# A change to a kernel

A Trainium2 kernel in raw Bass. Each change is traced through the code before it is run; then its result is given, and at the end why.

## The inputs

From the reference program:

~~~python
D_MODEL = 1024
BATCH = 1
SEQ = 256
DEPTH = 2
CHUNK = 64
N_MIXERS = 2
N_CONV_LAYERS = (DEPTH + 1) // 2
N_MLA_LAYERS = DEPTH // 2
D_FF = 2816
FFN_RES_WEIGHT = 0.5
CONV_WIDTH = 31
N_HEADS = 8
QK_NOPE = 128
QK_ROPE = 64
V_HEAD = 128
Q_LORA = 512
KV_LORA = 256
ROPE_THETA = 10000.0
Q_BLOCK = 128
RMS_EPS = 1e-6
POS_OFFSET_MAX = 65536
DEPTH_2 = 1
GRID_W = 64
CTX_LEN = 256
HG_HEADS = 4
HG_DK = 128
HG_DV = 128
HG_KEY = HG_HEADS * HG_DK
HG_VAL = HG_HEADS * HG_DV
HG_CHUNK = 64
ATT_HEADS = 8
ATT_KV_HEADS = 2
ATT_HEAD_DIM = 64
ATT_GROUPS = ATT_HEADS // ATT_KV_HEADS
ATT_Q = ATT_HEADS * ATT_HEAD_DIM
ATT_KV = ATT_KV_HEADS * ATT_HEAD_DIM
ROPE_AXIS_DIM = ATT_HEAD_DIM // 2
N_EXPERTS = 16
EC_CAPACITY_FACTOR = 2
EXPERT_FF = 1024
IN_SPLITS = (HG_KEY, HG_KEY, HG_KEY, HG_VAL, HG_VAL, ATT_Q, ATT_KV, ATT_KV, D_MODEL, D_MODEL)
IN_COLS = 3 * HG_KEY + 2 * HG_VAL + ATT_Q + 2 * ATT_KV + 2 * D_MODEL
N_MOD = 6
NORM_EPS = 1e-6
_drawn_inputs = setup_inputs
def setup_inputs(seed=0):
    out = dict(first_inputs(seed))
    for name, value in second_inputs(seed + 1).items():
        if name != "x":
            out[name + "_2"] = value
    return out
def setup_inputs(seed=0):
    import zlib
    import numpy as np
    out = dict(_drawn_inputs(seed))
    spreads = {}
    factors = {'ffn_norm1': 4.048,
     'mix_norm': 3.57,
     'ffn_norm2': 4.658,
     'conv_norm': 3.602,
     'mla_q_norm': 8.0,
     'mla_kv_norm': 8.0,
     'ctx_2': 4.542,
     'b_mod_2': 3.941,
     'norm2_g_2': 3.02,
     'hg_norm_g_2': 4.694,
     'q_norm_g_2': 8.0,
     'k_norm_g_2': 8.0}
    for name, (base, spread) in spreads.items():
        noise = np.random.default_rng([zlib.crc32(name.encode()), seed]).standard_normal(out[name].shape)
        drawn = base * np.exp(spread * noise) if base else spread * noise
        out[name] = __import__('jax').numpy.asarray(drawn.astype(out[name].dtype))
    for name, factor in factors.items():
        out[name] = (out[name] * factor).astype(out[name].dtype)
    return out
~~~

## The kernel

This version passes the check below. Parts that the changes do not touch are left out, as marked.

~~~python
from contextlib import ExitStack
import numpy as np
import concourse.bass as bass
from concourse import mybir
F32 = mybir.dt.float32
F32R = mybir.dt.float32r
I32 = mybir.dt.int32
U8 = mybir.dt.uint8
BF16 = mybir.dt.bfloat16
ALU = mybir.AluOpType
ACT = mybir.ActivationFunctionType
AX_X = mybir.AxisListType.X
# ... lines 13 to 15 left out
T = 256
TT = T // P
FF = 2816
# ... lines 19 to 21 left out
FF_CHUNK = 256
FF_STEPS = FF // FF_CHUNK
# ... lines 24 to 26 left out
UKV_KEYS, UKV_VALUES, ROPE_BANK = 2, ((4, 0), (4, 7)), 5
# ... lines 28 to 35 left out
EXPERTS, CAP, EFF = 16, 32, 1024
# ... lines 37 to 39 left out
STREAM = [("ffn0", 33), ("pw1", 8), ("mod_conv", 4), ("pw2", 1), ("mod_more", 4), ("pw2_end", 3), ("mod_gap", 2),
# ... lines 41 to 43 left out
FIRST = {}
_at = 0
for _name, _n in STREAM:
    FIRST[_name] = _at
# ... lines 48 to 54 left out
SPLIT = ("ffn0", "pw1", "pw2", "pw2_end", "ffn1", "ffn2", "ffn3")
# ... lines 56 to 63 left out
X_PIECES = {"ffn0": 4, "pw1": 4, "pw2": 4, "ffn1": 4, "ffn2": 4, "mla": 4, "mla_q": 1, "mla_kv": 1, "ffn3": 4,
            "merged": 4}
X_BEFORE = {name: sum(list(X_PIECES.values())[:i]) for i, name in enumerate(X_PIECES)}
NORMS = ("ffn0", "conv_in", "conv_out", "context", "ffn1", "ffn2", "mla", "mla_q", "mla_kv", "ffn3", "tokens", "final1")
NORM = {name: i + 1 for i, name in enumerate(NORMS)}
SQ_PIECES = {name: 4 if name in ("conv_out", "tokens") else 0 if name == "final1" else 1 for name in NORMS}
SQ_ALL = sum(SQ_PIECES.values())
SQ_BEFORE = {name: sum(SQ_PIECES[m] for m in NORMS[:i]) for i, name in enumerate(NORMS)}
# ... lines 72 to 155 left out
def build(nc, x, positions, ffn_norm1, ffn1_w1, ffn1_w3, ffn1_w2, mix_norm, ffn_norm2, ffn2_w1, ffn2_w3, ffn2_w2,
# ... lines 157 to 168 left out
    with ExitStack() as ctx:
# ... lines 170 to 172 left out
        def sem(name):
            if name not in sems:
                sems[name] = ctx.enter_context(nc.semaphore(name))
            return sems[name]
        ps = ctx.enter_context(nc.psum_tensor("banks", [P, 8, 512], F32))
# ... lines 178 to 191 left out
        squares = sb("squares", [P, KD, 2 * T])
# ... lines 193 to 241 left out
        x_split = split_tensor("x_split", [P, 2, KD, T], ROWS_AT)
# ... lines 243 to 279 left out
        def tap_room(j):
            if j in (2, 3):
                room = arena[:, ARENA - 2048 + 1024 * (j - 2):ARENA - 2048 + 1024 * (j - 1)]
            elif j in (4, 5):
                return squares[:, 4 * (j - 4):4 * (j - 4) + 4, T:2 * T]
# ... lines 285 to 301 left out
        gated_r = nc.alloc_sbuf_tensor_at("gated_r", [P, KD, 256], F32R, offset=gated_at)
        tail_r = split_tensor("tail_r", [P, KD, 256], TAIL_AT)
        mla_x = split_tensor("mla_x", [P, 2, KD, T], 12 * T)
        lat_lo, lat_hi = split_tensor("lat_lo", [P, 6, T], 0), split_tensor("lat_hi", [P, 6, T], 33 * T)
        o_hi, o_lo = squares_r[:, :, 0:T], split_tensor("o_lo", [P, MLA_HEADS, T], 33 * T)
        def mla_room(name, j):
# ... lines 308 to 313 left out
            return gated_r[:, 0:4, :] if (name, j) == ("mla_a", 3) else gated_r[:, :, :]
# ... lines 315 to 343 left out
        x_hi = nc.alloc_sbuf_tensor_at("x_hi", [P, KD, 2 * T], F32R, offset=ring_at + 4 * (4 * SLOT + 16))
        x_rest = nc.alloc_sbuf_tensor_at("x_rest", [P, KD, 2 * T], F32R, offset=xn_at)
        w_rest = nc.alloc_sbuf_tensor_at("w_rest", [P, 4, KD, 256], F32R, offset=ring_at)
        w_gates = split_tensor("w_gates", [P, 2, SLOT], gates_at + 16)
        w_roots = nc.alloc_sbuf_tensor_at("w_roots", [P, KD, P], F32R, offset=roots_at)
# ... lines 349 to 354 stand in the diff
            if s == 19:
                return w_roots[:, :, :] if o == 0 else w_gates[:, 1, 1024:2048].rearrange("p (k c) -> p k c", k=KD)
            return w_hi(s)[:, :, o * P:o * P + P]
        def w_lo_half(s, o):
# ... lines 359 to 365 stand in the diff
        q_lvl = log_f.rearrange("p a t -> p (a t)").rearrange("p (r h t) -> p r h t", r=2, h=HG_HEADS)
        k_lvl = log_b.rearrange("p a t -> p (a t)").rearrange("p (r h t) -> p r h t", r=2, h=HG_HEADS)
# ... lines 368 to 414 left out
        GROUP = 4
# ... lines 416 to 429 left out
        squares_flat = squares[:, :, :].rearrange("p k t -> p (k t)")
# ... lines 431 to 458 left out
        x_banks = banks(0, 4).rearrange("p (k t) -> p k t", t=T)
# ... lines 460 to 477 left out
        PROJ = [("q", 0), ("q", 1), ("ff", 2), ("ff", 3), ("fb", 4), ("fb", 5), ("i", 6), ("i", 7), ("g", 8), ("g", 9),
                ("aq", 10), ("aq", 11), ("ak", 12), ("av", 12)] + [("ga", 13 + i) for i in range(4)] + \
# ... lines 480 to 482 left out
        LATER = 3
        EARLY = len(PROJ) - LATER
        LATER_BANK = (1, 6, 7)
        def proj_bank(step):
            if step >= EARLY:
                return LATER_BANK[step - EARLY]
            return 2 * (step % PAIRS) if step < EARLY - 1 else 5
# ... lines 490 to 492 left out
        def _(sp):
# ... lines 494 to 501 left out
            for half in range(2):
                c = slice(512 * half, 512 * half + 512)
# ... lines 504 to 525 left out
            def ffn(f):
                n0 = FIRST[f"ffn{f}"]
                w1, w3, w2 = w_ffn[f]
                def up(n, w, c, more):
                    wait_free(sp, n, more)
                    src = w.rearrange("(k p) (s c) -> s p k c", p=P, c=FF_CHUNK)[bass.ds(c, 1)]
                    sp.dma_start(slot(n).rearrange("p (k c) -> p k c", k=KD),
                                 src.rearrange("o p k c -> p (o k) c")).then_inc(slot_full[PLACE[n]], 16)
# ... lines 534 to 538 left out
                if f == 0:
                    for half, arrived in ((0, sem("first_half_in")), (1, slot_full[PLACE[n0]])):
                        c = slice(P * half, P * half + P)
                        sp.dma_start(slot(n0).rearrange("p (k c) -> p k c", k=KD)[:, :, c],
                                     w1.rearrange("(k p) c -> p k c", p=P)[:, :, c]).then_inc(arrived, 16)
                else:
                    up(n0, w1, 0, 0)
                up(n0 + 1, w3, 0, 0)
# ... lines 547 to 549 left out
                for c in range(first):
                    n = n0 + 2 + 3 * c
                    up(n, w1, c + 1, 0)
                    if n == SLOTS - 1:
                        small_inputs()
                    up(n + 1, w3, c + 1, 0)
                    down(n + 2, c, 0)
                with sp.Fori(0, (FF_STEPS - 1 - first) // 2) as i:
                    for j in range(first, first + 2):
                        n = n0 + 2 + 3 * j
                        up(n, w1, 2 * i + (1 + j), 6 * i)
                        up(n + 1, w3, 2 * i + (1 + j), 6 * i)
                        down(n + 2, 2 * i + j, 6 * i)
                down(n0 + 32, FF_STEPS - 1, 0)
# ... lines 564 to 632 left out
            sp.wait_ge(sem("hg_normed"), 1)
# ... lines 634 to 675 left out
        def _(pe):
            mm = pe.matmul
            def done(ins):
                ins.then_inc(slot_free, 1)
# ... lines 680 to 707 left out
            def sum_squares(m, k_tiles, n, bank, first=0, weights=None, at=0):
                per = k_tiles // SQ_PIECES[m]
                for i in range(k_tiles):
                    if i % per == 0:
                        pe.wait_ge(sem("squares_ready"), SQ_BEFORE[m] + i // per + 1)
                    w = ones[:, 0:P] if weights is None else weights[:, i:i + 1].to_broadcast([P, P])
                    last = mm(ps[:, bank, 0:n], w, squares[:, first + i, at:at + n],
# ... lines 715 to 720 left out
            def ffn(f):
                n0 = FIRST[f"ffn{f}"]
                steps = FF_STEPS * f
                def norm_sums():
                    pe.wait_ge(sem("squares_added"), f + 1 + f // 3)
                    if f == 3:
                        pe.wait_ge(sem("mod_copied"), MOD_SUM["last"])
                    for k in range(2):
                        last = mm(ps[:, 7, 0:T], ones[:, 0:P], squares[:, k, 0:T], start=(k == 0), stop=(k == 1))
                    last.then_inc(sem("sumsq_ready"), 1)
# ... lines 731 to 734 left out
                def up(n, bank, more, first=False, between=None):
                    for o in range(2):
                        if o == 1 and between is not None:
                            between()
                        wait_split(n, o, more)
                        for k in range(KD):
                            if first and o == 0 and k % 2 == 0:
                                if f > 0:
                                    clear(k // 2)
                                wait_x(f"ffn{f}", k // 2 + 1)
                            last = mm3(ps[:, bank, o * T:o * T + T], n, o, k, lambda part: x_split[:, part, k, :],
                                       start=(k == 0), stop=(k == KD - 1))
                        last.then_inc(half_done, 1)
# ... lines 748 to 757 left out
                        last.then_inc(half_done, 1)
                up(n0, 4, 0, first=True)
# ... lines 760 to 770 stand in the diff
                with pe.Fori(0, FF_STEPS // 2) as i:
                    for j in range(2):
                        n = n0 + 2 + 3 * j
                        b = 4 + (1 + j) % 2
                        up(n, b, 6 * i)
                        up(n + 1, b + 2, 6 * i)
                        down(n + 2, j, 6 * i, 2 * i)
                down(n0 + 32, FF_STEPS - 1, 0, 0, final=True)
            def split_product(n, bank, between=None):
                for o in range(2):
                    if o == 1 and between is not None:
                        between()
# ... lines 783 to 801 left out
            def added_sums(count, bank, at=0):
                pe.wait_ge(sem("conv_added"), count)
                for k in range(2):
                    last = mm(ps[:, bank, 0:T], ones[:, 0:P], squares[:, k, at:at + T], start=(k == 0), stop=(k == 1))
                last.then_inc(sem("sumsq_ready"), 1)
            def conv_sums(first, start=False, stop=False):
                for k in (first, first + 1):
                    last = mm(ps[:, 6, 0:T], ones[:, 0:P], squares[:, k, 0:T], start=(start and k == first),
                              stop=(stop and k == first + 1))
                return last
            def square_product(name, n_slots, src, bank0=0, k_tiles=KD, half_cols=256, halves=None):
                for j in range(n_slots):
# ... lines 814 to 816 left out
                    for o in range(per):
                        tile = j * per + o
                        for k in range(k_tiles):
                            if halves is not None and tile == 0 and k % 4 == 0:
                                pe.wait_ge(sem(halves), k // 4 + 1)
# ... lines 822 to 834 left out
            for j in range(KD):
# ... lines 836 to 840 left out
                else:
                    split_product(n, j % 4, between=(lambda: added_sums(1, 4)) if j == 1 else None)
            def mod_product(pair, cond, bank, first=True, last=True):
                for half in range(2):
                    n = MOD_PAIR[pair] + half
                    wait_full(pe, n)
                    for g in range(4):
                        ins = mm(ps[32 * g:32 * g + 32, bank, :], cond[:, 2 * (pair % 4) + half, :],
                                 slot(n)[:, 512 * g:512 * g + 512], start=(first and half == 0), stop=(last and half == 1))
                    done(ins)
# ... lines 851 to 884 left out
            pe.wait_ge(sem("squares_ready"), SQ_BEFORE["conv_out"] + 4)
            conv_sums(0)
            pe.wait_ge(sem("squares_ready"), SQ_BEFORE["conv_out"] + 5)
# ... lines 888 to 891 left out
            for j in range(4):
                if j == 0:
                    first_product(pw2_slot(j), 0, "pw2", [(0, 0), (1, 0), (0, 1), (1, 1), (2, 0), (2, 1), (3, 0), (3, 1)])
                else:
                    split_product(pw2_slot(j), j, between=(lambda: added_sums(3, 4, at=T)) if j == 1 else None)
# ... lines 897 to 906 left out
            def mla_norm_sums():
                pe.wait_ge(sem("squares_added"), 4)
                for k in range(2):
                    last = mm(ps[:, 4, 0:T], ones[:, 0:P], squares[:, k, 0:T], start=(k == 0), stop=(k == 1))
                last.then_inc(sem("sumsq_ready"), 1)
            mod_product(6, cond_late, 5, last=False)
            for j in range(3):
                hi, lo = mla_room("mla_a", j), mla_place("mla_a", j, ring_r)
                for o in range(2):
                    wait_part("mla_a", j, o)
                    c = slice(o * P, o * P + P)
# ... lines 918 to 1055 left out
            def hg_round(r):
# ... lines 1057 to 1062 left out
                        q = hg_q if r == ROUND_DIAG else q_lvl[:, r % 2]
                        last = mm(ps[:, 6 + s, hd * P:hd * P + P], k_lvl[:, r % 2, hd, s * P:s * P + P],
                                  q[:, hd, t * P:t * P + P], start=True, stop=True)
# ... lines 1066 to 1072 stand in the diff
                if PAIRS <= step < EARLY:
                    pe.wait_ge(sem("proj_taken"), step - PAIRS + 1)
                if step == 0:
# ... lines 1076 to 1087 left out
                if name == "i":
                    wait_rest(s, 1)
                    lo = w_rest[:, PLACE[n], :, :]
                    for t in range(4):
                        for k in range(KD):
                            tokens = slice(t * P, t * P + P)
                            for part, (x_, w_) in enumerate(((x_hi, w_hi(s)), (x_hi, lo), (x_rest, w_hi(s)))):
                                last = mm(ps[:, b + t // 2, (t % 2) * T:(t % 2) * T + T], x_[:, k, tokens], w_[:, k, :],
                                          start=(k == 0 and part == 0), stop=(k == KD - 1 and part == 2))
                    done(last)
                    return
# ... lines 1099 to 1105 stand in the diff
                    for k in range(KD):
                        if step == 1 and o == 0 and k == 4:
                            pe.wait_ge(sem("x_parts"), 4)
                        hi, lo = w_hi_half(s, o)[:, k, :], w_lo_half(s, o)[:, k, :]
                        mm(out_, hi, x_hi[:, k, rows], start=(k == 0), stop=False)
                        mm(out_, hi, x_rest[:, k, rows], start=False, stop=False)
# ... lines 1112 to 1118 stand in the diff
                if step == 1:
                    turn_mod(mod_rows_late[:, 1, :], "final", 7, 0)
                if step == 2:
                    pe.wait_ge(sem("squares_added"), 6)
                    for k in range(2):
                        last = mm(ps[:, 6, 0:T], ones[:, 0:P], squares[:, k, 0:T], start=(k == 0), stop=(k == 1))
# ... lines 1125 to 1131 left out
            pe.wait_ge(sem("proj_taken"), EARLY - 2)
# ... lines 1133 to 1141 left out
            pe.wait_ge(sem("proj_taken"), EARLY)
# ... lines 1143 to 1155 left out
            project(EARLY)
# ... lines 1157 to 1179 left out
            pe.wait_ge(sem("proj_taken"), EARLY + 1)
            for c in range(2):
                last = mm(ps[:, c, :], ones[:, 0:P], o_sq[:, 2 * c:2 * c + 2, :].rearrange("p a t -> p (a t)"),
                          start=True, stop=True)
            last.then_inc(sem("pe_mark"), 1)
# ... lines 1185 to 1191 stand in the diff
                if i >= 2:
                    pe.wait_ge(sem("att_exp"), 2 * (i - 1))
                for half in range(2):
                    rows = slice(64 * half, 64 * half + 64)
# ... lines 1196 to 1198 left out
            def att_turn(i):
                pe.wait_ge(sem("att_p"), i + 1)
                pe.wait_ge(sem("proj_taken"), EARLY + LATER)
# ... lines 1202 to 1207 left out
            def att_values(i):
                pair, t = i // TT, i % TT
                pe.wait_ge(sem("att_pt"), 2 * i + 2)
                v = slice((pair // 2) * ATT_HD, (pair // 2) * ATT_HD + ATT_HD)
                c = (pair % 2) * T + t * P
                for b in range(4):
                    for half in range(2):
                        last = mm(ps[64 * half:64 * half + 64, 4 + pair // 2, c:c + P], att_v[:, b, v],
# ... lines 1216 to 1225 stand in the diff
                    att_values(i - 3)
            pe.wait_ge(sem("att_exp"), 2 * PAIR_UNITS)
# ... lines 1228 to 1268 left out
            def row_sums(square, first=False, stop=False):
                for t in range(TT):
                    last = mm(ps[:, 5 + t, 0:1], square[:, t * P:t * P + P], ones[:, 0:1], start=first, stop=stop)
# ... lines 1272 to 1307 left out
            for a in range(2):
                pe.wait_ge(sem("squares_ready"), SQ_ALL + 4 + a)
# ... lines 1310 to 1367 left out
            def expert(e):
                group, own = e // GROUP, slice((e % GROUP) * CAP, (e % GROUP) * CAP + CAP)
# ... lines 1370 to 1390 left out
                for m in range(2):
                    for j in range(4):
                        if e == 0 and m == 0:
                            pe.wait_ge(sem("x_exp_taken"), j + 1)
                        product(m, j, lambda k: x_exp[:, k, own])
# ... lines 1396 to 1401 left out
                for k in range(4):
                    for half in range(2):
                        own = ident.rearrange("p (j half s) -> p half j s", half=2, s=CAP)[:, half, :, :]
                        last = mm(ps[64 * half:64 * half + 64, 7, 64 * k:64 * k + 64],
                                  hid_e.rearrange("p (c i) -> p i c", i=4)[:, k, :], own, start=True, stop=True)
# ... lines 1407 to 1415 left out
                for t in range(TT):
                    for half in range(2):
                        rows_ = slice(64 * half, 64 * half + 64)
# ... lines 1419 to 1430 left out
        def _(act):
            fn = act.activation
            act.wait_ge(sem("gains_ready"), 1)
            def square(src, first, n):
                k_tiles = src.shape[1]
                fn(squares[:, first:first + k_tiles, 0:n], src, ACT.Square).then_inc(sem("squares_ready"), 1)
            def square_pieces(before):
                fn(small[:, 28:29], eps_col[:, 0:1], ACT.Sqrt)
                for piece in range(4):
                    act.wait_ge(sem("h_updated"), before + piece + 1)
                    square(h[:, 2 * piece:2 * piece + 2, :], 2 * piece, T)
# ... lines 1442 to 1459 left out
            def start_products(n0, gain, updates, norm, bank):
                if n0 not in (FIRST["ffn0"], FIRST["ffn1"]):
# ... lines 1462 to 1464 left out
                elif n0 == FIRST["ffn2"]:
                    wait_done(act, FIRST["ffn1"] + 31)
                elif n0 - 1 in HALF:
                    wait_done(act, n0 - 2)
                for k in range(KD):
                    if n0 == FIRST["ffn0"]:
# ... lines 1471 to 1475 left out
                    elif k % 2 == 0:
                        act.wait_ge(sem("h_updated"), 4 * (updates - 1) + k // 2 + 1)
                    src = x_banks[:, k, :] if n0 == FIRST["ffn0"] else h[:, k, :]
                    ins = fn(x_split[:, 0, k, :], src, ACT.Copy, scale=gain[:, k:k + 1])
                    if k % 2 == 1:
                        ins.then_inc(sem("x_hi"), 1)
# ... lines 1482 to 1493 stand in the diff
                split_hi(n0 + 2, 0)
                root(norm, bank, D)
            def ffn(f, gain):
                n0 = FIRST[f"ffn{f}"]
                steps = FF_STEPS * f
# ... lines 1499 to 1515 left out
                with act.Fori(0, FF_STEPS // 2 - 1) as i:
                    chunk(0, i)
                    chunk(1, i)
                chunk(FF_STEPS - 3, 0)
                chunk(FF_STEPS - 2, 0, last=True)
                split_hi(n0 + 32, 1, columns=False)
                hidden_hi(FF_STEPS - 1, 0)
            def gains(name, layer):
                return vec_a[:, ROWS_A[name] + KD * layer:ROWS_A[name] + KD * layer + KD]
            def shift(m, c, half, row=0):
                for k in range(KD):
# ... lines 1527 to 1529 left out
                    ins = fn(o, o, ACT.Identity, bias=mod[:, row + k, c:c + 1])
                    if k % 2 == 1:
                        ins.then_inc(sem("modulated"), 1)
# ... lines 1533 to 1560 left out
            def square_pair(pair):
                if pair > 0:
                    act.wait_ge(sem("taps_copied"), pair)
                square(conv_acc[:, 2 * pair:2 * pair + 2, :], 2 * pair, T)
# ... lines 1565 to 1573 left out
            fn(squares[:, :, T:2 * T], ctx_rows, ACT.Square).then_inc(sem("squares_ready"), 1)
# ... lines 1575 to 1583 left out
                fn(x_g, x_g, ACT.Silu).then_inc(sem("x_hi"), 1)
# ... lines 1585 to 1609 left out
            for k in range(KD):
                if k % 2 == 0:
                    act.wait_ge(sem("h_updated"), 4 * 3 + k // 2 + 1)
                ins = fn(mla_x[:, 0, k, :], h[:, k, :], ACT.Copy, scale=gains("mix_norm", 1)[:, k:k + 1])
                if k % 2 == 1:
                    ins.then_inc(sem("x_hi"), 1)
            square(h[:, :, :], 0, T)
# ... lines 1617 to 1620 left out
            square(latent[:, 0:4, :], 0, T)
# ... lines 1622 to 1625 left out
            fn(lat_hi[:, 0:4, :], latent_n[:, 0:4, :], ACT.Copy).then_inc(sem("x_hi"), 1)
            act.wait_ge(sem("root_applied"), KD // 2 + 2)
            square(latent[:, 4:6, :], 4, T)
# ... lines 1629 to 1631 left out
            fn(lat_hi[:, 4:6, :], latent_n[:, 4:6, :], ACT.Copy).then_inc(sem("x_hi"), 1)
# ... lines 1633 to 1638 left out
            def take_keys(j):
                wait_done(act, FIRST["ukv"] + j)
                fn(k_nope[:, 4 * j:4 * j + 4, :].rearrange("p a t -> p (a t)"), banks(UKV_KEYS, 2), ACT.Copy)
                for t in range(TT):
                    ins = fn(v_tok[:, t, 4 * j:4 * j + 4, :].rearrange("p a v -> p (a v)"), ps[:, UKV_VALUES[j][t], :], ACT.Copy)
                ins.then_inc(sem("ukv_taken"), 1)
# ... lines 1645 to 1680 left out
            ffn(3, gains("ffn_norm2", 1))
            square_pieces(4 * 5)
# ... lines 1683 to 1689 stand in the diff
                    fn(w_hi_half(s, o), w_in_half(s, o), ACT.Copy).then_inc(sem("w_hi_ready"), 1)
            split_in(1)
# ... lines 1692 to 1698 left out
            split_in(2)
# ... lines 1700 to 1703 left out
            def taken(step):
                name, s = PROJ[step]
                b = proj_bank(step)
                if name == "ak":
# ... lines 1708 to 1714 left out
                elif name in ("ff", "fb"):
# ... lines 1716 to 1718 left out
                elif name == "i":
                    last = fn(hg_v[:, :, 256 * i:256 * i + 256].rearrange("p (b t) c -> p b t c", b=2),
                              two.rearrange("p b (t c) -> p b t c", c=256), ACT.Copy)
                elif name == "g":
                    last = fn(hg_gate[:, 2 * i:2 * i + 2, :].rearrange("p a t -> p (a t)"), one, ACT.Silu)
                elif name == "aq":
                    last = fn(att_q[:, 2 * i:2 * i + 2, :].rearrange("p a t -> p (a t)"), one, ACT.Copy)
                elif name == "ak":
# ... lines 1727 to 1729 left out
                elif name == "av":
                    last = fn(att_v.rearrange("p b c -> p (b c)"), one, ACT.Copy)
                else:
# ... lines 1733 to 1743 stand in the diff
                    dr, log = (0, log_f) if step == 3 else (1, log_b)
                    act.wait_ge(sem("proj_taken"), step + 1)
# ... lines 1746 to 1757 left out
                if step == 16:
                    act.wait_ge(sem("round_scores"), ROUNDS)
                    fn(att_sq[:, 0:4 * T], att_q.rearrange("p a t -> p (a t)"), ACT.Square)
                    fn(att_sq[:, 4 * T:8 * T], att_k.rearrange("p a t -> p (a t)"), ACT.Square
# ... lines 1762 to 1773 left out
            split_in(19)
            taken(EARLY)
            split_in(20)
            act.wait_ge(sem("pe_mark"), PE_MARK["hg_out"])
            fn(o_sq.rearrange("p a t -> p (a t)"), banks(2, 2), ACT.Square).then_inc(sem("hg_sq_ready"), 1)
# ... lines 1779 to 1782 left out
            fn(o_flat, banks(0, 2), ACT.Ln, bias=eps_col[:, 0:1], scale=1.0 / P).then_inc(sem("hg_log"), 1)
            act.wait_ge(sem("hg_log"), 1)
            fn(o_flat, o_flat, ACT.Exp, scale=-0.5).then_inc(sem("hg_rstd"), 1)
            taken(EARLY + 1)
# ... lines 1787 to 1801 left out
            for i in range(PAIR_UNITS + 2):
# ... lines 1803 to 1806 left out
                if i == 1:
                    taken(EARLY + 2)
# ... lines 1809 to 1813 left out
            def merged_round(piece):
                act.wait_ge(sem("merged_ready"), piece + 1)
                own = slice(2 * piece, 2 * piece + 2)
                fn(merged_hi[:, own, :], merged[:, own, :], ACT.Copy).then_inc(sem("x_hi"), 1)
# ... lines 1818 to 1821 left out
            act.wait_ge(sem("hg_normed"), 1)
# ... lines 1823 to 1831 left out
            for piece in range(3):
# ... lines 1833 to 1837 left out
                fn(h_sq if piece == 0 else h_sq_next, h[:, 2 * piece:2 * piece + 2, :], ACT.Square
                   ).then_inc(sem("squares_ready"), 1)
            act.wait_ge(sem("squares_added"), 8)
            for a in range(2):
                act.wait_ge(sem("h_updated"), 4 * 7 + a)
                fn(h_sq_next[:, a, :], h[:, KD - 2 + a, :], ACT.Square).then_inc(sem("squares_ready"), 1)
# ... lines 1844 to 1866 left out
            for j in range(4):
                act.wait_ge(sem("x_exp_product"), j + 1)
                for k in (2 * j, 2 * j + 1):
                    ins = modulated_rows(k, ps[:, 5 + j % 2, (k % 2) * P:(k % 2) * P + P])
                ins.then_inc(sem("x_exp_taken"), 1)
            spread_of(0)
            for e in range(EXPERTS):
# ... lines 1874 to 1879 left out
                if e % GROUP == GROUP - 1 and not final:
                    group = e // GROUP + 1
                    for k in range(KD):
                        if k % 4 == 0:
                            act.wait_ge(sem("x_exp_product"), 4 + 2 * (group - 1) + k // 4 + 1)
                        ins = modulated_rows(k, ps[:, 4 + k // 4, (k % 4) * P:(k % 4) * P + P])
                        if k % 4 == 3:
                            ins.then_inc(sem("x_exp_taken"), 1)
# ... lines 1888 to 1891 left out
            for t in range(TT):
                act.wait_ge(sem("moe_out"), t + 1)
                fn(xn_flat[:, t * D:t * D + D], banks(2 * t, 2), ACT.Square,
# ... lines 1895 to 1899 left out
        def _(dve):
            steps = [0]
            def step(ins):
                ins.then_inc(sem("dve_step"), 1)
# ... lines 1904 to 1930 left out
                dve.wait_ge(sem("x_hi"), X_BEFORE[name] + g + 1)
# ... lines 1932 to 1934 left out
            def add_squares(own):
                step(dve.tensor_tensor(own[:, 0:4], own[:, 0:4], own[:, 4:8], ALU.add))
                settle()
                dve.tensor_tensor(own[:, 0:2], own[:, 0:2], own[:, 2:4], ALU.add).then_inc(sem("conv_added"), 1)
            def split_lo(n, o, columns=True, more_halves=0):
                dve.wait_ge(sem("half_hi"), HALF[n] + o + 1 + more_halves)
                if o == 1 and n >= 1 and n - 1 not in HALF:
                    dve.wait_ge(slot_free, n)
                ins = dve.tensor_tensor(half_part(n, o, 1), half_slot(n, o, columns), half_part(n, o, 0).bitcast(F32),
                                        ALU.subtract)
                ins.then_inc(sem("half_split") if o == 0 else slot_free, 1)
            def split_lo_slot(n, columns=True):
                for o in range(2):
                    split_lo(n, o, columns)
            def gains(name, layer=0):
                return vec_a[:, ROWS_A[name] + KD * layer:ROWS_A[name] + KD * layer + KD]
            def update(factor, after, slots=None, f=None, los_last=False, rows=x_split):
                def lo(piece):
                    dve.wait_ge(sem("x_hi"), X_BEFORE[after[0]] + piece + 1)
                    for k in (2 * piece, 2 * piece + 1):
                        ins = dve.scalar_tensor_tensor(rows[:, 1, k, :], h[:, k, :], after[1][:, k:k + 1],
                                                       rows[:, 0, k, :].bitcast(F32), ALU.mult, ALU.subtract)
                    ins.then_inc(sem("x_split_ready"), 1)
                for piece in range(4):
                    if factor is not None:
                        if slots is not None:
                            wait_done(dve, slots(piece))
                        elif piece < 3:
# ... lines 1963 to 1981 left out
                dve.wait_ge(sem("mod_copied"), MOD_SUM[summed] - 1)
                dve.tensor_tensor(rows, ps[:, bank, :], rows, ALU.add).then_inc(sem("mod_copied"), 1)
# ... lines 1984 to 1995 stand in the diff
                split_lo(n0 + 2, 0)
                root(f"ffn{f}")
                scale = rstd[:, 0:T].unsqueeze(1).to_broadcast([P, 2, T])
# ... lines 1999 to 2004 left out
                def combine(n, c, more_halves, more):
                    wait_done(dve, n, more_halves)
                    scaled(c, hidden[:, c % 2, :, :], 6).then_inc(sem("up_scaled"), 1)
                    dve.wait_ge(sem("up_scaled"), done + c + 1 + more)
                    dve.wait_ge(sem("silu_ready"), done + c + 1 + more)
                    flat = hidden[:, c % 2, :, :].rearrange("p k t -> p (k t)")
                    dve.tensor_tensor(flat, silu_gate[:, c % 2, :], flat, ALU.mult).then_inc(sem("hidden_ready"), 1)
                    dve.wait_ge(sem("hid_hi"), done + c + 1 + more)
                    dve.tensor_tensor(hid_split[:, c % 2, 1, :, :], hidden[:, c % 2, :, :],
                                      hid_split[:, c % 2, 0, :, :].bitcast(F32), ALU.subtract
                                      ).then_inc(sem("hid_split_ready"), 1)
                def chunk(j, i, last=False):
                    n = n0 + 2 + 3 * j
                    split_lo(n, 1, True, 12 * i)
                    combine(n - 1 - (j > 0), j, 12 * i, 2 * i)
                    for s in (1, 2):
                        for o in range(2):
                            split_lo(n + s, o, s < 2, 12 * i)
                    split_lo(n + 3, 0, not last, 12 * i)
                    gate(n, 1 + j, 12 * i, 2 * i)
                gate(n0, 0, 0, 0)
                with dve.Fori(0, FF_STEPS // 2 - 1) as i:
                    chunk(0, i)
# ... lines 2028 to 2035 stand in the diff
                    split_lo(after_slot, 0)
                elif after_slot is not None:
                    split_lo_slot(after_slot)
                update(0.5, after, f=f, rows=rows)
                if after_slot == FIRST["ffn2"]:
                    split_lo(after_slot, 1)
            dve.wait_ge(sem("gains_ready"), 1)
            for piece in range(4):
                if piece == 2:
                    split_lo(FIRST["ffn0"], 0)
                dve.wait_ge(sem("x_hi"), X_BEFORE["ffn0"] + piece + 1)
                for k in (2 * piece, 2 * piece + 1):
                    ins = dve.scalar_tensor_tensor(x_split[:, 1, k, :], x_banks[:, k, :], gains("ffn_norm1", 0)[:, k:k + 1],
                                                   x_split[:, 0, k, :].bitcast(F32), ALU.mult, ALU.subtract)
                ins.then_inc(sem("x_split_ready"), 1)
            split_lo(FIRST["ffn0"], 1)
            for piece in range(4):
                dve.tensor_copy(h[:, 2 * piece:2 * piece + 2, :], x_banks[:, 2 * piece:2 * piece + 2, :]
                                ).then_inc(sem("h_loaded"), 1)
            ffn(0, after_slot=FIRST["pw1"], after=("pw1", gains("mix_norm", 0)))
            dve.wait_ge(sem("h_updated"), 4 * 1)
            split_lo(FIRST["pw1"] + 1, 0)
            dve.wait_ge(sem("squares_ready"), SQ_BEFORE["conv_in"] + 1)
            add_squares(squares[:, :, 0:T])
            split_lo(FIRST["pw1"] + 1, 1)
            split_lo(FIRST["pw1"] + 2, 0)
            root("conv_in")
            split_lo(FIRST["pw1"] + 2, 1)
# ... lines 2064 to 2100 left out
            def taps(*runs):
                for i in range(max(last - first for j, first, last in runs)):
                    for j, first, last in runs:
# ... lines 2104 to 2115 left out
                        ins = dve.scalar_tensor_tensor(acc, u, w_dw[:, j, w:w + 1], acc, ALU.mult, ALU.add)
                        if w < CONV_W - 1:
                            step(ins)
                            tap_done[j] = steps[0]
                        else:
                            ins.then_inc(sem("conv_done"), 1)
# ... lines 2122 to 2126 left out
            split_lo(FIRST["pw1"] + 5, 0)
            glu(1)
            split_lo(FIRST["pw1"] + 5, 1)
# ... lines 2130 to 2133 left out
            split_lo(FIRST["pw1"] + 7, 0)
            glu(2)
            split_lo(FIRST["pw1"] + 7, 1)
# ... lines 2137 to 2145 left out
            before = SQ_BEFORE["conv_out"]
            dve.wait_ge(sem("squares_ready"), before + 2)
            dve.tensor_tensor(squares[:, 2:4, 0:T], squares[:, 2:4, 0:T], squares[:, 4:6, 0:T], ALU.add
# ... lines 2149 to 2152 left out
            for g in range(4):
                for k in (2 * g, 2 * g + 1):
                    ins = dve.scalar_tensor_tensor(x_in[:, k, :], conv_acc[:, k, :], gains("conv_norm")[:, k:k + 1],
                                                   rstd[:, 0:T], ALU.mult, ALU.mult)
                ins.then_inc(sem("piece_normed"), 1)
# ... lines 2158 to 2161 left out
            add_squares(squares[:, :, T:2 * T])
            split_lo(pw2_slot(2), 0)
            root("context", T)
            split_lo(pw2_slot(2), 1)
# ... lines 2166 to 2199 left out
            split_lo(FIRST["ffn1"], 0)
            update(1.0, ("ffn1", gains("ffn_norm2", 0)), pw2_slot, los_last=True)
            split_lo(FIRST["ffn1"], 1)
# ... lines 2203 to 2208 left out
            dve.wait_ge(sem("squares_ready"), SQ_BEFORE["mla"] + 1)
            step(dve.tensor_tensor(squares[:, 0:4, 0:T], squares[:, 0:4, 0:T], squares[:, 4:8, 0:T], ALU.add))
            settle()
            dve.tensor_tensor(squares[:, 0:2, 0:T], squares[:, 0:2, 0:T], squares[:, 2:4, 0:T], ALU.add
# ... lines 2213 to 2221 left out
                dve.wait_ge(sem("x_hi"), X_BEFORE[name] + 1)
# ... lines 2223 to 2271 left out
            for half in range(2):
                rows = slice(64 * half, 64 * half + 64)
# ... lines 2274 to 2310 left out
            split_lo(FIRST["ffn3"], 0)
            update(1.0, ("ffn3", gains("ffn_norm2", 1)), lambda piece: FIRST["mla_o"] + piece)
            split_lo(FIRST["ffn3"], 1)
# ... lines 2314 to 2316 left out
            def rest_in(s):
                for o in range(2):
                    dve.wait_ge(sem("w_hi_ready"), MLA_ALL + 2 * s - 1 + o)
                    dve.tensor_tensor(w_lo_half(s, o), w_in_half(s, o), w_hi_half(s, o).bitcast(F32), ALU.subtract
                                      ).then_inc(sem("w_rest_ready"), 1)
# ... lines 2322 to 2325 left out
            rest_in(1)
            for g in range(4):
# ... lines 2328 to 2331 left out
                rest_x(g + 1, slice(2 * g, 2 * g + 2), slice(T, 2 * T))
            for g in range(2):
                rest_x(g + 5, slice(4 * g, 4 * g + 4), slice(0, T))
            rest_in(2)
            mod_add(11, mod_rows_late[:, 1, :], 5, "final")
            own = squares[:, :, 0:T]
            step(dve.tensor_tensor(own[:, 0:4], own[:, 0:4], own[:, 4:8], ALU.add))
            settle()
            dve.tensor_tensor(own[:, 0:2], own[:, 0:2], own[:, 2:4], ALU.add).then_inc(sem("squares_added"), 1)
            rest_in(3)
# ... lines 2342 to 2345 left out
            rest_in(4)
# ... lines 2347 to 2361 left out
            for dr, (key, log) in enumerate(((key_f, log_f), (key_b, log_b))):
                rest_in(5 + 2 * dr)
# ... lines 2364 to 2370 left out
                if dr == 0:
                    rest_in(6)
            settle()
            def halves(a, h_):
# ... lines 2375 to 2377 left out
            def decay_args(r_):
                h_ = half_of[r_]
                n = T // (2 * h_)
                for dr in range(2):
                    run = pre_x[:, dr, :, 1 - dr:1 - dr + T]
                    left, right = halves(run, h_)
                    d_left, d_right = halves(decay[:, r_ % 2, dr], h_)
# ... lines 2385 to 2389 left out
            def decayed(r_):
# ... lines 2391 to 2399 left out
                q_l, q_r = halves(q_out, h_)
                k_l, k_r = halves(k_out, h_)
                src_l, src_r = halves(hg_q, h_)
                kf_l, _ = halves(key_f[:, :, T:2 * T], h_)
                _, kb_r = halves(key_b[:, :, T:2 * T], h_)
                f_l, f_r = halves(decay[:, r_ % 2, 0], h_)
                b_l, b_r = halves(decay[:, r_ % 2, 1], h_)
# ... lines 2407 to 2425 left out
            for r_ in range(ROUNDS):
                if r_ in REST:
                    rest_in(REST[r_])
# ... lines 2429 to 2441 left out
            rest_in(16)
# ... lines 2443 to 2446 left out
            rest_in(17)
# ... lines 2448 to 2451 left out
            rest_in(18)
# ... lines 2453 to 2459 left out
            rest_in(19)
# ... lines 2461 to 2470 left out
            step(dve.tensor_tensor(sq[:, 0:4, :], banks(4, 2).rearrange("p (a t) -> p a t", t=T), sin_q, ALU.mult))
            step(dve.tensor_tensor(sq[:, 4:6, :], banks(7, 1).rearrange("p (a t) -> p a t", t=T), sin_k, ALU.mult))
# ... lines 2473 to 2478 stand in the diff
            r = ROWS_B["hg_norm_g_2"]
            for hd in range(HG_HEADS):
# ... lines 2481 to 2487 stand in the diff
                                  negate=True).then_inc(sem("att_max"), 1)
            def att_norm(i):
# ... lines 2490 to 2517 left out
            for piece in range(4):
# ... lines 2519 to 2522 left out
                own = slice(2 * piece, 2 * piece + 2)
                o, m = gate_b[:, own, :], merged[:, own, :]
# ... lines 2525 to 2530 left out
                dve.wait_ge(sem("x_hi"), X_BEFORE["merged"] + piece + 1)
                dve.tensor_tensor(merged_lo[:, own, :], m, merged_hi[:, own, :].bitcast(F32), ALU.subtract
                                  ).then_inc(sem("x_split_ready"), 1)
            for j in range(4):
# ... lines 2535 to 2543 left out
                if j in (1, 2):
                    dve.wait_ge(sem("squares_ready"), SQ_ALL + j + 1)
# ... lines 2546 to 2566 left out
            E16 = slice(0, EXPERTS)
# ... lines 2568 to 2584 left out
            def picked(group):
                iota = const("iota").unsqueeze(1).to_broadcast([P, GROUP, CAP])
                for t in range(TT):
                    own = slot_tok[:, t, GROUP * group:GROUP * group + GROUP].unsqueeze(2).to_broadcast([P, GROUP, CAP])
                    last = dve.tensor_tensor(picks[:, t, :].rearrange("p (e c) -> p e c", e=GROUP), iota, own, ALU.is_equal)
# ... lines 2590 to 2636 left out
~~~

## The check

Each version is built for the chip and then run in the instruction-level simulator with its race detector on. The run must end, and the outputs must be finite and agree with the reference within bounds. A version can fail by a data race, a semaphore race, a deadlock, NaN or inf, wrong values, a read of memory that it has not written, or a refusal by the build. The simulator fills memory that was never written with NaN and refuses most reads of bytes that still belong to an earlier tile.

## Change 1, to the kernel above

~~~diff
--- before.py
+++ after.py
@@ -349,6 +349,8 @@
         def w_hi(s):
             if s in (14, 16, 18, 20):
                 return x_hi[:, :, 0:T]
+            if s == 7:
+                return gated_r[:, :, :]
             own = 0 if s < 12 and s % 2 == 1 or s == 13 else 1
             return w_gates[:, own, :].rearrange("p (k c) -> p k c", k=KD)
         def w_hi_half(s, o):
@@ -359,7 +361,7 @@
             return w_rest[:, PLACE[w_in_slot(s)], :, o * P:o * P + P]
         def w_in_half(s, o):
             return slot(w_in_slot(s)).rearrange("p (k c) -> p k c", k=KD)[:, :, o * P:o * P + P]
-        HI_BEFORE = {14: 12, 15: 12, 16: 14, 17: 15, 18: 16, 19: 17, 20: 18}
+        HI_BEFORE = {7: 5, 9: 7, 14: 12, 15: 12, 16: 14, 17: 15, 18: 16, 19: 17, 20: 18}
         hg_gate = gated[:, 0, :].rearrange("p (a t) -> p a t", t=T)
         state0 = gated[:, 1, :].rearrange("p (d h v) -> p d h v", d=2, h=HG_HEADS)
         decay = squares[:, :, :].rearrange("p k t -> p (k t)").rearrange("p (r d h t) -> p r d h t", r=2, d=2, h=HG_HEADS)
@@ -760,11 +762,11 @@
                 if f == 0:
                     pe.wait_ge(sem("consts_in"), 16)
                     pe.wait_ge(sem("h_loaded"), 4)
+                    pe.wait_ge(sem("squares_ready"), SQ_BEFORE["ffn0"] + 1)
                     for b in range(4):
                         clear(b)
-                else:
-                    norm_sums()
-                up(n0 + 1, 6, 0, between=norm_sums if f == 0 else None)
+                norm_sums()
+                up(n0 + 1, 6, 0)
                 pe.wait_ge(sem("std_ready"), NORM[f"ffn{f}"])
                 if f in (1, 2):
                     pe.wait_ge(sem("mod_copied"), MOD_SUM["gap" if f == 1 else "mid"])
@@ -1066,7 +1068,7 @@
                 last.then_inc(sem("round_scores"), 1)
             def wait_rest(s, o):
                 pe.wait_ge(sem("w_rest_ready"), MLA_ALL + 2 * s - 1 + o)
-            def project(step):
+            def project(step, halves=(0, 1)):
                 name, s = PROJ[step]
                 n = w_in_slot(s)
                 b = proj_bank(step)
@@ -1099,7 +1101,7 @@
                 wide = name in ("ff", "fb", "ak", "av")
                 pe.wait_ge(sem("x_parts"), 6 if wide else 2 if step == 1 else 4)
                 rows = slice(0, 2 * T) if wide else slice(T, 2 * T)
-                for o in {"ak": (0,), "av": (1,)}.get(name, (0, 1)):
+                for o in {"ak": (0,), "av": (1,)}.get(name, halves):
                     if o == 1:
                         wait_rest(s, 1)
                     out_ = ps[:, b + (o if name in ("ff", "fb") else 0), :] if wide else ps[:, b, o * T:o * T + T]
@@ -1112,7 +1114,7 @@
                         last = mm(out_, lo, x_hi[:, k, rows], start=False, stop=(k == KD - 1))
                 if name == "ak":
                     last.then_inc(sem("pe_mark"), 1)
-                else:
+                elif 1 in halves:
                     done(last)
             for step in range(EARLY):
                 project(step)
@@ -1185,7 +1187,7 @@
             pe.wait_ge(sem("router_shift_ready"), 1)
             project(EARLY + 1)
             pe.wait_ge(sem("att_ready"), 1)
-            pe.wait_ge(sem("hg_normed"), 1)
+            pe.wait_ge(sem("hg_log"), 1)
             pe.wait_ge(sem("proj_taken"), EARLY + 2)
             def att_scores(i):
                 pair, t = i // TT, i % TT
@@ -1216,10 +1218,13 @@
                                   att_pt[:, i % 2, half, b, :], start=(b == 0), stop=(b == 3), skip_group_check=True)
                 last.then_inc(sem("att_out"), 1)
             for i in range(PAIR_UNITS + 3):
+                if i == 1:
+                    project(EARLY + 2, (0,))
+                    pe.wait_ge(sem("hg_normed"), 1)
                 if i < PAIR_UNITS:
                     att_scores(i)
                 if i == 1:
-                    project(EARLY + 2)
+                    project(EARLY + 2, (1,))
                 if 2 <= i < PAIR_UNITS + 2:
                     att_turn(i - 2)
                 if i >= 3:
@@ -1482,12 +1487,12 @@
                 if n0 == FIRST["ffn0"]:
                     wait_full(act, n0)
                     split_hi(n0, 1)
+                    square(x_banks, 0, T)
                 split_hi(n0 + 1, 0)
-                if n0 == FIRST["ffn0"]:
-                    act.wait_ge(sem("h_loaded"), 4)
                 if n0 == FIRST["ffn3"]:
                     mod_copy(9, mod_rows_late[:, 1, :], 7)
-                square(h[:, :, :], 0, T)
+                if n0 != FIRST["ffn0"]:
+                    square(h[:, :, :], 0, T)
                 split_hi(n0 + 1, 1)
                 if n0 == FIRST["ffn1"]:
                     mod_copy(4, mod_rows_late[:, 0, :], 5)
@@ -1683,7 +1688,7 @@
             root("tokens", 4, D, eps=eps_sq)
             def split_in(s):
                 n = w_in_slot(s)
-                if s >= 3:
+                if s >= 3 and s != 7:
                     act.wait_ge(slot_free, w_in_slot(HI_BEFORE.get(s, s - 2)) + 1)
                 wait_full(act, n)
                 for o in range(2):
@@ -1733,11 +1738,11 @@
                     g, i = (gate_a, s - 13) if name == "ga" else (gate_b, s - 17)
                     last = fn(g[:, 2 * i:2 * i + 2, :].rearrange("p a t -> p (a t)"), one, ACT.Sigmoid)
                 last.then_inc(sem("proj_taken"), 1)
-            NEXT = {step: step + 2 for step in range(1, 12)} | {13: 14, 14: 15, 15: 16, 16: 17, 17: 18}
+            NEXT = {step: (step + 2,) for step in range(1, 12)} | {4: (6, 7), 5: ()} | {step: (step + 1,) for step in range(13, 18)}
             for step in range(EARLY):
                 taken(step)
-                if step in NEXT:
-                    split_in(NEXT[step])
+                for s in NEXT.get(step, ()):
+                    split_in(s)
                 if step == 2:
                     root("final1", 6, D, region=T)
                 if step in (3, 5):
@@ -1984,12 +1989,15 @@
             def ffn(f, after_slot=None, after=None, rows=x_split):
                 n0 = FIRST[f"ffn{f}"]
                 done = FF_STEPS * f
-                split_lo(n0 + 1, 0)
+                if f > 0:
+                    split_lo(n0 + 1, 0)
                 dve.wait_ge(sem("squares_ready"), SQ_BEFORE[f"ffn{f}"] + 1)
                 step(dve.tensor_tensor(squares[:, 0:4, 0:T], squares[:, 0:4, 0:T], squares[:, 4:8, 0:T], ALU.add))
                 settle()
                 dve.tensor_tensor(squares[:, 0:2, 0:T], squares[:, 0:2, 0:T], squares[:, 2:4, 0:T], ALU.add
                                   ).then_inc(sem("squares_added"), 1)
+                if f == 0:
+                    split_lo(n0 + 1, 0)
                 split_lo(n0 + 1, 1)
                 if f == 2:
                     mod_add(5, mod_rows_late[:, 0, :], 5, "mid")
@@ -2028,8 +2036,8 @@
                     chunk(1, i)
                 chunk(FF_STEPS - 3, 0)
                 chunk(FF_STEPS - 2, 0, last=True)
+                combine(n0 + 30, FF_STEPS - 1, 0, 0)
                 split_lo(n0 + 32, 1, columns=False)
-                combine(n0 + 30, FF_STEPS - 1, 0, 0)
                 if after_slot == FIRST["mla_a"]:
                     mla_weights("mla_a", 0)
                 elif after_slot == FIRST["ffn2"]:
@@ -2473,6 +2481,7 @@
             settle()
             dve.tensor_tensor(att_qr, rot[:, 0:4, :], sq[:, 0:4, :], ALU.add)
             dve.tensor_tensor(att_kr[:, :, T:2 * T], rot[:, 4:6, :], sq[:, 4:6, :], ALU.add).then_inc(sem("att_ready"), 1)
+            rest_in(20)
             dve.wait_ge(sem("hg_rstd"), 1)
             step(dve.tensor_tensor(o_sq, o_hg, hg_gate, ALU.mult))
             settle()
@@ -2481,7 +2490,6 @@
                 last = dve.scalar_tensor_tensor(o_hg[:, hd, :], ps[:, 2 + hd // 2, (hd % 2) * T:(hd % 2) * T + T],
                                                 vec_b[:, r + hd:r + hd + 1], o_sq[:, hd, :], ALU.mult, ALU.mult)
             last.then_inc(sem("hg_normed"), 1)
-            rest_in(20)
             def att_max(i):
                 dve.wait_ge(sem("att_scores"), i + 1)
                 dve.tensor_reduce(att_stat[:, 0, 2 * i:2 * i + 2], ps[:, 2 * (i % 2):2 * (i % 2) + 2, :], AX_X, ALU.max,
~~~

### Trace

1. The hunks, in order.
- a. `w_hi(7)` becomes `gated_r[:, :, :]` instead of `w_gates[:, 0]`.
- b. `HI_BEFORE` gains 7: 5 and 9: 7.
- c. PE ffn: for f == 0 a wait on `squares_ready` precedes `clear(b)`; `norm_sums()` now precedes `up(n0 + 1, 6, 0)` for every f.
- d. `project` gains `halves`; `done(last)` only if 1 is in `halves`.
- e. PE waits on `hg_log` 1 instead of `hg_normed` 1 before attention.
- f. At i == 1: `project(EARLY + 2, (0,))`, wait `hg_normed`, `att_scores(1)`, `project(EARLY + 2, (1,))`.
- g. ACT ffn0: `square(x_banks, 0, T)` reads PSUM banks 0 to 3; the `h_loaded` wait goes.
- h. `split_in(7)` skips the `slot_free` wait.
- i. `NEXT`: step 4 splits 6 and 7, step 5 nothing.
- j. DVE ffn0: `split_lo(n0 + 1, 0)` moves after the squares sum.
- k. DVE: `combine(n0 + 30, ...)` before `split_lo(n0 + 32, 1)`.
- l. DVE: `rest_in(20)` moves before the `hg_rstd` wait.

2. Hunk g, who touches banks 0 to 3. `x_banks = banks(0, 4)` holds k-tiles 2b and 2b+1 in bank b. ACT runs, in order: eight copies `fn(x_split[:, 0, k, :], src, ACT.Copy, ...)` with `x_hi` incremented at k = 1, 3, 5, 7 (values 1 to 4, `X_BEFORE["ffn0"]` = 0), then `wait_full(act, n0)`, `split_hi(n0, 1)`, and now `square(x_banks, 0, T)`. That is one activation over [128, 8, 256], all four banks, on all partitions. The operand is legal: ScalarE reads PSUM, and the Trainium skill ("ScalarE: Activation LUTs") gives 4K free elements as the PSUM limit, against 2048 here. The bytes are written, since the earlier copies on the same engine read the same tiles.

3. The DVE side of the same banks. In order:
- piece 0: wait `x_hi` 1, two `scalar_tensor_tensor` reading `x_banks[:, 0:2]`, bank 0.
- piece 1: wait `x_hi` 2, bank 1.
- piece 2: `split_lo(FIRST["ffn0"], 0)`, wait `x_hi` 3, bank 2.
- piece 3: wait `x_hi` 4, bank 3.
- `split_lo(FIRST["ffn0"], 1)`, which waits `half_hi` >= `HALF[n0] + 2`, the increment of ACT's `split_hi(n0, 1)`.
- four `dve.tensor_copy(h[:, 2 * piece:2 * piece + 2, :], x_banks[...])`, banks 0, 1, 2, 3, incrementing `h_loaded`.
- only then, inside `ffn(0)`, `dve.wait_ge(sem("squares_ready"), SQ_BEFORE["ffn0"] + 1)`, value 1.

In the passing code the `x_hi` waits hand each bank from ACT to DVE, and after k = 7 ACT leaves these banks: its square read `h` in SBUF after `h_loaded` 4.

4. Is the new square ordered against those DVE reads? ACT's last waits before it are `wait_full(act, n0)` and whatever `split_hi` holds; the body of `split_hi` is left out. For this first slot the printed code shows no DVE signal before the square: no wait on `x_split_ready`, and `act.wait_ge(sem("h_loaded"), 4)` is deleted. A wait on `h_loaded` could not hide in `split_hi(n0, 1)`, because the copies come after `split_lo(n0, 1)`, which itself needs `split_hi(n0, 1)`. So the square cannot be ordered after the copies. In the other direction the copies wait only for `half_hi` from `split_hi(n0, 1)`, the instruction before the square, and the `squares_ready` wait comes after them. Both engines are released by the same event: ACT starts the four-bank read while DVE runs one SBUF subtract and then copies out of banks 0 to 3. Both accesses are reads, but the Trainium skill ("PSUM — Partial Sum Buffer") states that two engines on one bank and quadrant collide, a ScalarE read with a VectorE read included, and that colliding readers get wrong data. The pair is unordered on every schedule: a PSUM bank conflict.

5. Hunk c against g and j. `clear(b)` on PE now follows `h_loaded` 4 and `squares_ready` 1, so both readers are done before PE writes banks 0 to 3. `norm_sums` waits `squares_added` 1. DVE reaches that after `squares_ready` 1, which ACT gives with no DVE dependence past `gains_ready`. `split_lo(n0 + 1, 0)` waits for `split_hi(n0 + 1, 0)`, which ACT issues right after the square. PE's `up(n0 + 1, ...)` then waits for that split. No cycle forms, and `squares_ready` still rises once for ffn0.

6. Hunks a, b, h, i. With `own = 0 if s < 12 and s % 2 == 1 or s == 13`, odd slots use `w_gates[:, 0]`: 1, 3, 5, formerly 7, 9, 11, 13. Slot 7 moves out, so slot 9 follows slot 5 in that room. `HI_BEFORE[9] = 7` equals the old default `s - 2`, a later slot than 5, so that wait suffices. The ACT order of splits stays 3, 4, 5, 6, 7, 8, so the `w_hi_ready` counts keep their meaning. `gated_r` is [128, 8, 256] float32r, the shape and dtype of the `w_gates` view. By its name and `offset=gated_at` it appears to share bytes with `gated`, whose `hg_gate` rows ACT writes in `taken` for "g" (steps 8 and 9), after PE's projections 6, 7, 8 in order. `state0 = gated[:, 1, :]` is another tenant, and its writer is left out. An earlier reader, `mla_room`, belongs to the MLA phase, which precedes ffn3 on PE. The printed lines show no fault here.

7. Hunks d, e, f. `att_max` reads `ps[:, 2 * (i % 2):2 * (i % 2) + 2, :]`, so `att_scores(0)` fills banks 0 and 1, `att_scores(1)` banks 2 and 3. Banks 0 and 1 were last read by ACT's `Ln` over `banks(0, 2)`, which increments `hg_log`; the new wait covers it. Banks 2 and 3 are read by DVE until `hg_normed`, and that wait stands before `att_scores(1)`. `project(EARLY + 2)` uses `LATER_BANK[2]` = 7. Half 0 writes columns 0:256, half 1 columns 256:512, each a complete group with its own `start`. The second start clears only written-bits, not half 0's data. `done` fires once, in the `(1,)` call, and the "av" and plain calls keep the default `halves`. Bank 7's DVE reader precedes `att_ready`, which PE has waited for. Lines at the head of `project` run twice and are partly left out.

8. Hunk l. `rest_in(20)` waits `w_hi_ready` for `split_in(20)`. On ACT, `split_in(20)` precedes the `hg_sq_ready` square and the `hg_rstd` increment, and it waits for slot 18's release by `project(EARLY)`, which PE issues before the row sums. DVE previously waited on `hg_rstd`, later on ACT than this split, so the new wait is met earlier and adds no cycle. The write to `w_lo_half(20, o)` depends on `PLACE`, which is left out.

9. Hunk k. `combine(n0 + 30, 10, ...)` waits for PE to finish slot n0 + 30, the last `up` of the loop (n = n0 + 2 + 27 = n0 + 29, then n + 1). It needs no half of slot n0 + 32. It then waits `hid_hi` from ACT's `hidden_hi(FF_STEPS - 1, 0)`, which follows `split_hi(n0 + 32, 1)` on ACT. That split feeds `split_lo(n0 + 32, 1)` and does not depend on it. PE's final `down` needs both results, in either order, so the swap holds.

10. Weighing. Steps 5 to 9 show no deadlock or miscount on the printed lines; the `gated_r` sharing in step 6 stays open but comes far later in the run. Step 4 gives a fault in the first ffn: `square(x_banks, 0, T)` on ACT and the four `tensor_copy` reads on DVE share banks 0 to 3 with no semaphore between them, whatever the schedule. The remaining doubt is whether the detector flags a read against a read. The forecast is a PSUM bank conflict, reported as a data race.

Verdict before the run: it fails with a data race (chance of passing: 17 in 100).

### Result

The version failed with a data race.

~~~text
PsumBankConflict: PSUM bank conflict (core 0): DVE READ(banks) and the earlier Activation READ(banks) both use PSUM bank 0, partitions 0-31, and nothing orders them: the earlier instruction is Activation instruction #11 and engine DVE is only synchronized with Activation instructions through #2.
Prior Instruction I-8536 : ACT Activation out=[dt.float32@squares_set:[[4096, 128], [512, 8], [1, 256]]] in=[dt.float32@banks_set:[[4096, 128], [1, 2048]], 0, 1, 0] func=ActivationFunctionType.Square  update:S[squares_ready]++1
Current Instruction I-9978 : DVE TensorScalarPtr wait:S[x_hi]>=1 out=[dt.float32r@x_split_50_set+2048:[[4096, 128], [1, 256]]] in=[dt.float32@banks_set:[[4096, 128], [1, 256]], dt.float32@vec_a_set:[[70, 128], [1, 1]], dt.float32@x_split_50_set:[[4096, 128], [1, 256]]] op0=AluOpType.mult reverse0=False op1=AluOpType.subtract reverse1=False apply_transpose=False is_tensor_scalar_addr=False is_scalar_tensor_tensor=True is_tensor_tensor_scan=False negate_second_output=False 
~~~

## Trying a fix

Step 4 found it: Activation #11 is `square(x_banks, 0, T)`. DVE, synchronized only through #2, pairs already at its bank 0 `scalar_tensor_tensor` (`x_hi` 1), before the copies step 4 names. The square must follow `x_split_ready` 4 and precede the copies, keeping it independent of `h_loaded`.

~~~diff
--- before.py
+++ after.py
@@ -1488,4 +1488,5 @@
                     wait_full(act, n0)
                     split_hi(n0, 1)
+                    act.wait_ge(sem("x_split_ready"), X_BEFORE["ffn0"] + 4)
                     square(x_banks, 0, T)
                 split_hi(n0 + 1, 0)
@@ -2058,4 +2059,5 @@
                 ins.then_inc(sem("x_split_ready"), 1)
             split_lo(FIRST["ffn0"], 1)
+            dve.wait_ge(sem("squares_ready"), SQ_BEFORE["ffn0"] + 1)
             for piece in range(4):
                 dve.tensor_copy(h[:, 2 * piece:2 * piece + 2, :], x_banks[:, 2 * piece:2 * piece + 2, :]
~~~

The two waits put the ACT square after the last DVE subtract and before the first DVE copy, on every bank. No cycle forms: DVE reaches `x_split_ready` 4 and `split_lo(FIRST["ffn0"], 1)` on ACT work that precedes the square, and both counts are raised by one engine each. The risk is a later fault hidden by this one, mainly the sharing of `gated_r` or the left-out `PLACE` that `w_lo_half` uses for slot 20. A pass is more likely than not. Chance of passing: 72 in 100.

The patched version passed the check.

The run confirms that the bank conflict is gone and that `gated_r`, step 6's open point, raises nothing in the simulator; the patched version was not run on a chip. The patch cures the fault and keeps every hunk. It gives up overlap: the single square waits for all four DVE pieces, and each copy waits for all four banks. No run tested a hunk alone, so none is proven by itself.

## Why change 1 failed

The deciding rule is in the Trainium skill ("PSUM — Partial Sum Buffer"): two engines may not use one bank and quadrant at once, reads included. In the original kernel ACT left the banks after its k = 7 copy, and its square read `h` in SBUF after `h_loaded` 4. On a chip the skill states that overlapping readers raise `PSUM_COLLISION` and mostly get wrong data; whether these two would overlap in time there is not run.

The trace in hindsight. Step 4 decided it, with a real pair, although the message names an earlier one among the reads listed in step 3. Step 4 noted the missing `x_split_ready` wait only for the printed code, since the body of `split_hi` is left out; the message shows that nothing orders that read. Step 10's doubt is settled: the detector flags a read against a read. The patched version keeps the `gated_r` sharing and hunks d to f, k and l, so together they pass in the simulator. Steps 6, 7 and 8 rested partly on left-out lines, step 6 also on a guess from names.

To carry over. When an access to PSUM is added or moved, as here where a read moves from an SBUF copy to the PSUM source, list every other engine's access to the same banks and quadrants, reads included, and find the semaphores that order each one before or after the new access.
